# A change to a kernel

A Trainium2 kernel in Tile. Each change is traced through the code before it is run; then its result is given, and at the end why.

## The inputs

From the reference program:

~~~python
D_MODEL = 1024
BATCH = 1
SEQ = 512
DEPTH = 2
CHUNK = 64
MEM_LEN = 256
POOL_GROUPS = 4
POOL_WINDOWS = (2, 4, 8, 16)
POOL_WIDTH = D_MODEL // 2
POOL_GC = POOL_WIDTH // POOL_GROUPS
N_HEADS = 8
HEAD_DIM = 64
ATTN_WIDTH = N_HEADS * HEAD_DIM
IDX_HEADS = 8
IDX_DIM = 64
TOPK_MAX = 256
Q_BLOCK = 128
ATTN_SCALE = HEAD_DIM ** -0.5
IDX_W_SCALE = (IDX_DIM ** -0.5) * (IDX_HEADS ** -0.5)
MEM_HEADS = 4
MEM_HEAD_DIM = 128
MEM_WIDTH = MEM_HEADS * MEM_HEAD_DIM
MEM_SCALE = MEM_HEAD_DIM ** -0.5
N_BRANCH = 3
REL_BUCKETS = 32
REL_MAX_DIST = 1024
EPS = 1e-6
NEG = -1e30
IN_SPLITS = (POOL_WIDTH, POOL_WIDTH,
             ATTN_WIDTH, ATTN_WIDTH, ATTN_WIDTH, ATTN_WIDTH,
             IDX_HEADS * IDX_DIM, IDX_DIM, IDX_HEADS,
             MEM_WIDTH, MEM_WIDTH,
             N_BRANCH * D_MODEL)
IN_COLS = sum(IN_SPLITS)
kernel_name = "hybrid_pool_dsa_mem_gated_trunk"
_drawn_inputs = setup_inputs
def setup_inputs(seed: int = 0) -> dict:
    key = jax.random.key(seed)
    ks = jax.random.split(key, 14)
    f32 = jnp.float32
    nrm = lambda k, shape, scale: jax.random.normal(k, shape, f32) * scale
    return {
        "x": nrm(ks[0], (BATCH, SEQ, D_MODEL), 1.0),
        "mem": nrm(ks[1], (BATCH, MEM_LEN, D_MODEL), 1.0),
        "norm_g": 1.0 + nrm(ks[2], (DEPTH, D_MODEL), 0.02),
        "w_in": nrm(ks[3], (DEPTH, D_MODEL, IN_COLS), D_MODEL ** -0.5),
        "pool_w": nrm(ks[4], (DEPTH, POOL_GROUPS, POOL_GC, POOL_GC), POOL_GC ** -0.5),
        "pool_scale": 1.0 + nrm(ks[5], (DEPTH, POOL_WIDTH), 0.02),
        "mem_norm_g": 1.0 + nrm(ks[6], (DEPTH, D_MODEL), 0.02),
        "w_mem_kv": nrm(ks[7], (DEPTH, D_MODEL, 2 * MEM_WIDTH), D_MODEL ** -0.5),
        "w_branch": nrm(ks[8], (DEPTH, N_BRANCH, POOL_WIDTH, D_MODEL), POOL_WIDTH ** -0.5),
        "w_out": nrm(ks[9], (DEPTH, D_MODEL, D_MODEL), D_MODEL ** -0.5),
        "rel_bias": nrm(ks[10], (REL_BUCKETS, N_HEADS), 0.5),
        "final_g": 1.0 + nrm(ks[11], (D_MODEL,), 0.02),
    }
def setup_inputs(seed=0):
    import zlib
    import numpy as np
    out = dict(_drawn_inputs(seed))
    spreads = {}
    factors = {'norm_g': 3.569, 'pool_scale': 6.372, 'mem_norm_g': 8.0, 'final_g': 2.829}
    for name, (base, spread) in spreads.items():
        noise = np.random.default_rng([zlib.crc32(name.encode()), seed]).standard_normal(out[name].shape)
        drawn = base * np.exp(spread * noise) if base else spread * noise
        out[name] = __import__('jax').numpy.asarray(drawn.astype(out[name].dtype))
    for name, factor in factors.items():
        out[name] = (out[name] * factor).astype(out[name].dtype)
    return out
~~~

## The kernel

This version passes the check below.

~~~python
from contextlib import ExitStack
import numpy as np
import concourse.bass as bass
import concourse.tile as tile
from concourse import mybir
from concourse.masks import make_identity
from concourse._compat import with_exitstack
F32 = mybir.dt.float32
F32R = mybir.dt.float32r
AF = mybir.ActivationFunctionType
ALU = mybir.AluOpType
AX = mybir.AxisListType
PSUM = bass.MemoryType.PSUM
DRAM = bass.MemoryType.DRAM
P = 128
D = 1024
S = 512
M = 256
DEPTH = 2
KT = D // P
H = 8
DH = 64
MH = 4
TOPK = 128
NQ = S // P
EPS = 1e-6
NEG = -1e30
TAKEN = -3e38
ATTN_SCALE = 64 ** -0.5
IDX_W_SCALE = (64 ** -0.5) * (8 ** -0.5)
MEM_SCALE = 128 ** -0.5
NREL = 640
C_PU, C_PZ, C_AQ, C_AK, C_AV, C_AZ = 0, 512, 1024, 1536, 2048, 2560
C_IQ, C_IK, C_MQ, C_MZ, C_G = 3072, 3584, 3656, 4168, 4680
TILED = (("iq", C_IQ, 4), ("mq", C_MQ, 4), ("pu", C_PU, 4), ("aq", C_AQ, 4), ("ak", C_AK, 4),
         ("mz", C_MZ, 4), ("pz", C_PZ, 4), ("az", C_AZ, 4), ("g0", C_G, 8), ("g1", C_G + 1024, 8),
         ("g2", C_G + 2048, 8))
TILE_AT = {}
_n = 0
for _name, _c, _k in TILED:
    TILE_AT[_name] = _n
    _n += _k
N_TILED = _n
G_NORM, G_MEM, G_POOL, G_FINAL = 0, 8, 16, 40
@with_exitstack
def kernel_body(
    ctx: ExitStack,
    tc: tile.TileContext,
    xT: bass.AP,
    memT: bass.AP,
    small: bass.AP,
    w_tiled: bass.AP,
    w_idx: bass.AP,
    w_av: bass.AP,
    w_pool: bass.AP,
    w_mk: bass.AP,
    w_mv: bass.AP,
    w_br: bass.AP,
    w_out: bass.AP,
    rel_bias: bass.AP,
    onehot: bass.AP,
    out: bass.AP,
):
    nc = tc.nc
    V, A, G, T = nc.vector, nc.scalar, nc.gpsimd, nc.tensor
    cpool = ctx.enter_context(tc.tile_pool(name="cpool", bufs=1))
    keep = ctx.enter_context(tc.tile_pool(name="keep", bufs=1))
    wpool = ctx.enter_context(tc.tile_pool(name="wpool", bufs=3))
    work = ctx.enter_context(tc.tile_pool(name="work", bufs=2))
    dram = ctx.enter_context(tc.tile_pool(name="dram", bufs=1, space=DRAM))
    psum = ctx.enter_context(tc.tile_pool(name="psum", bufs=1, space=PSUM))
    count = [0]
    on_pe, on_pool, on_act, on_dve, on_sp = [], [], [], [], []
    def matmul(*a, **kw):
        on_pe[:] = [T.matmul(*a, **kw)]
    def behind_pe():
        return tc.issue_after(on_pe[0].ins)
    def nm(base):
        count[0] += 1
        return f"{base}_{count[0]}"
    N_S2 = 56
    SH1, PUMP1, PUMP2 = 0, 2, 9
    IQ_AT = (2, 3)
    MS = (2, 4, 5)
    def s2(base, dt=F32, shape=(P, S)):
        return work.tile(list(shape), dt, tag="s2", name=nm(base), bufs=N_S2)
    def wide(base):
        return work.tile([P, 1280], F32, tag="wide", name=nm(base), bufs=3)
    def small_tile(base, shape, dt=F32, bufs=6):
        return work.tile(list(shape), dt, tag=base, name=nm(base), bufs=bufs)
    PSUM_BUFS = {"pj": 3, "at": 2, "tr": 2, "pv": 1}
    def bank(tag, shape=(P, S)):
        return psum.tile(list(shape), F32, tag=tag, name=nm(tag), bufs=PSUM_BUFS[tag])
    def pj():
        return bank("pj")
    ident = cpool.tile([P, P], F32, tag="ident", name="ident")
    make_identity(nc, ident)
    ones = cpool.tile([P, 1], F32, tag="ones", name="ones")
    G.memset(ones, 1.0)
    mhalf = cpool.tile([P, 4], F32, tag="mhalf", name="mhalf")
    G.memset(mhalf, -0.5)
    warm = cpool.tile([P, 4], F32, tag="warm", name="warm")
    mask0 = cpool.tile([P, P], F32, tag="mask0", name="mask0")
    G.memset(mask0, 0.0)
    G.memset(mask0[0:64, 64:128], NEG)
    gains = cpool.tile([P, 48], F32, tag="gains", name="gains")
    edge = cpool.tile([P, 4, 16], F32, tag="edge", name="edge")
    for g in range(4):
        w = 2 << g
        for t in range(16):
            G.memset(edge[:, g, t:t + 1], float(np.float32(w) / np.float32(min(t + 1, w))))
    h_hi = [keep.tile([P, S], F32R, tag=f"hh{k}", name=f"hh{k}") for k in range(KT)]
    h_lo = [keep.tile([P, S], F32R, tag=f"hl{k}", name=f"hl{k}") for k in range(KT)]
    mem_row = cpool.tile([P, M], F32, tag="mem_row", name="mem_row")
    mem_col = cpool.tile([P, 4], F32, tag="mem_col", name="mem_col")
    pool_share = [0, 0]
    def sub_lo(out_lo, src, hi):
        pool_share[0] += pool_share[1]
        eng = V
        if pool_share[0] >= 4:
            pool_share[0] -= 4
            eng = G
        eng.tensor_sub(out_lo, src, hi)
    def split(hi, lo, src):
        A.copy(hi, src)
        return V.tensor_sub(lo, src, hi)
    def split_scaled(hi, lo, src, scale):
        on_act[:] = [A.mul(hi, src, scale)]
        return V.scalar_tensor_tensor(lo, src, scale, hi.bitcast(F32), op0=ALU.mult, op1=ALU.subtract)
    def chunk(src, n=1024, eng=None):
        raw = wpool.tile([P, 1024], F32, tag="wraw", name=nm("wraw"), bufs=3)
        nc.sync.dma_start(raw[:, :n], src)
        hi = wpool.tile([P, 1024], F32R, tag="whi", name=nm("whi"), bufs=3)
        lo = wpool.tile([P, 1024], F32R, tag="wlo", name=nm("wlo"), bufs=3)
        A.copy(hi[:, :n], raw[:, :n])
        if eng is None:
            sub_lo(lo[:, :n], raw[:, :n], hi[:, :n])
        else:
            eng.tensor_sub(lo[:, :n], raw[:, :n], hi[:, :n])
        return hi, lo
    def mm3(ps, w_hi, w_lo, r_hi, r_lo, start, stop):
        matmul(ps, w_hi, r_hi, start=start, stop=False)
        matmul(ps, w_hi, r_lo, start=False, stop=False)
        matmul(ps, w_lo, r_hi, start=False, stop=stop)
    def mm3v(ps, t_hi, t_lo, w_hi, w_lo, start, stop):
        matmul(ps, t_hi, w_hi, start=start, stop=False)
        matmul(ps, t_hi, w_lo, start=False, stop=False)
        matmul(ps, t_lo, w_hi, start=False, stop=stop)
    def project(c, r_hi, r_lo, nk=KT, off=0, m=P, c0=0, n=S, out=None):
        hi, lo = c
        ps = pj() if out is None else out
        for k in range(nk):
            a = slice(off + k * m, off + k * m + m)
            mm3(ps[:m, :n], hi[:, a], lo[:, a], r_hi[k][:, c0:c0 + n], r_lo[k][:, c0:c0 + n],
                k == 0, k == nk - 1)
        return ps
    def tiled(l, name, i, c0=0, n=S, out=None):
        return project(chunk(w_tiled[l, TILE_AT[name] + i]), h_hi, h_lo, c0=c0, n=n, out=out)
    def square_sums(col, sq, nb, start, stop):
        for b in range(nb):
            matmul(col[:, b:b + 1], sq[:, b * P:(b + 1) * P], ones, start=start and b == 0, stop=stop,
                     skip_group_check=True)
    def rstd_cols(col, nb, r):
        v = small_tile("rs_v", [P, 4])
        V.tensor_scalar(v[:, :nb], col[:, :nb], 1.0 / D, EPS, op0=ALU.mult, op1=ALU.add)
        on_pool[:] = [G.tensor_tensor(r[:, :nb], v[:, :nb], mhalf[:, :nb], op=ALU.pow)]
    def spread(r, nb):
        pb = bank("at")
        for b in range(nb):
            matmul(pb[:, b * P:(b + 1) * P], r[:, b:b + 1].to_broadcast([P, P]), ident,
                     start=True, stop=True)
        return pb
    def norm_add(sums, k, xk, n=S, apart=KT - 1):
        sq = s2("sq")[:, :n]
        on_act[:] = [A.activation(sq, xk, AF.Square)]
        last = on_act[0]
        if k not in (0, apart):
            last = V.tensor_add(sums[0], sums[0], sq)
        else:
            sums.append(sq)
        return last
    def norm_cols(sums, nb=NQ):
        col = bank("tr")
        for i, sq in enumerate(sums):
            square_sums(col, sq, nb, i == 0, i == len(sums) - 1)
        r = small_tile("rs_r", [P, 4])
        rstd_cols(col, nb, r)
        return r
    def norm_x(l, x, pb):
        for k in range(KT):
            hf = s2("hf")
            g = 20 * l + G_NORM + k
            V.scalar_tensor_tensor(hf, x[k], gains[:, g:g + 1], pb, op0=ALU.mult, op1=ALU.mult)
            A.copy(h_hi[k], hf)
            V.tensor_sub(h_lo[k], hf, h_hi[k])
    def load_mem(ks=range(0, KT, 2)):
        ms = []
        for k in ks:
            t = s2("mem", shape=(P, 2, M))
            on_sp[:] = [nc.sync.dma_start(t, memT[k * P:(k + 2) * P, :].rearrange("(a p) m -> p a m", p=P))]
            ms.append(t)
        return ms
    def mem_parts(l, m, k):
        hi = s2("memh", F32R, (P, 2, M))
        lo = s2("meml", F32R, (P, 2, M))
        for a in range(2):
            g = 20 * l + G_MEM + k + a
            on_dve[:] = [split_scaled(hi[:, a, :], lo[:, a, :], m[:, a, :], gains[:, g:g + 1])]
        return [hi[:, 0, :], hi[:, 1, :]], [lo[:, 0, :], lo[:, 1, :]]
    def mem_k(l, h, mh, ml, c, banks):
        if h % 2 == 0:
            banks.append(pj())
        project(c, mh, ml, n=M, out=banks[-1][:, h % 2 * M:h % 2 * M + M])
    def mem_k_norm(banks):
        fs = []
        for ps in banks:
            fs.append(s2("mkf", shape=(P, 2, M)))
            V.tensor_mul(fs[-1], ps.rearrange("p (a m) -> p a m", a=2),
                         mem_row[:, None, :].to_broadcast([P, 2, M]))
        return fs
    def mem_k_end(fs):
        mk = []
        for f in fs:
            hi = s2("mkh", F32R, (P, 2, M))
            lo = s2("mkl", F32R, (P, 2, M))
            split(hi, lo, f)
            mk += [(hi[:, 0, :], lo[:, 0, :]), (hi[:, 1, :], lo[:, 1, :])]
        return mk
    def mem_v(l, c, b, mh, ml, part, pv):
        hi, lo = part
        for a in range(2):
            k = 2 * c + a
            w = slice(a * 512, a * 512 + 512)
            tk = slice(b * P, b * P + P)
            mm3v(pv[b], mh[k][:, tk], ml[k][:, tk], hi[:, w], lo[:, w], k == 0, k == KT - 1)
    def mem_v_end(pv):
        mv = []
        for b in range(2):
            hi = s2("mvh", F32R)
            lo = s2("mvl", F32R)
            split_scaled(hi, lo, pv[b], mem_col[:, b:b + 1])
            mv.append((hi, lo))
        return mv
    nc.scalar.dma_start(gains, small)
    A.activation(warm, mhalf, AF.Square)
    raw, hi, lo = (wpool.tile([P, 1024], t, tag=g, name=nm(g), bufs=3)
                   for t, g in ((F32, "wraw"), (F32R, "whi"), (F32R, "wlo")))
    mem0, mh, ml = [], [], []
    for i in range(2):
        c = slice(i * 512, (i + 1) * 512)
        mem0 += load_mem((4 * i,))
        nc.sync.dma_start(raw[:, c], w_mk[0, 0, :, c])
        mem0 += load_mem((4 * i + 2,))
        for k in (4 * i, 4 * i + 2):
            a, b = mem_parts(0, mem0[k // 2], k)
            mh += a
            ml += b
            if k == 4 * i:
                A.copy(hi[:, c], raw[:, c])
                V.tensor_sub(lo[:, c], raw[:, c], hi[:, c])
    first = [(hi, lo)]
    with tc.issue_after(on_sp[0].ins), tc.issue_after(on_act[0].ins), tc.issue_after(on_dve[0].ins):
        first += [chunk(w_mk[0, 1], eng=V)]
    sq = []
    for k in range(0, KT, 2):
        sq.append(s2("sq", shape=(P, 2, M)))
        G.tensor_mul(sq[-1], mem0[k // 2], mem0[k // 2])
        if k > 0:
            G.tensor_add(sq[0], sq[0], sq[-1])
    x = [s2("x") for _ in range(KT)]
    def load_x(*ks):
        for k in ks:
            last = nc.sync.dma_start(x[k], xT[k * P:(k + 1) * P, :])
        return tc.issue_after(last.ins)
    sums = []
    with load_x(0, 1):
        first.append(chunk(w_mk[0, 2], eng=V))
        behind = load_x(2, 3, 4)
    for k in range(3):
        norm_add(sums, k, x[k])
    with behind, tc.issue_after(on_act[0].ins):
        first.append(chunk(w_mk[0, 3], eng=V))
        behind = load_x(5, 6, 7)
    for k in range(3, 7):
        last = norm_add(sums, k, x[k])
    norm_add(sums, 7, x[7])
    banks, pv = [], [pj(), bank("pv")]
    mem_k(0, 0, mh, ml, first[0], banks)
    for h in (1, 2):
        with behind_pe():
            mem_k(0, h, mh, ml, first[h], banks)
    with behind_pe():
        col = bank("tr")
        for a in range(2):
            square_sums(col, sq[0][:, a, :], 2, a == 0, a == 1)
    with behind, tc.issue_after(last.ins), tc.issue_after(on_act[0].ins):
        rstd_cols(col, 2, mem_col)
        parts_v = [chunk(w_mv[0, c], eng=V) for c in range(2)]
    with behind_pe():
        mem_k(0, 3, mh, ml, first[3], banks)
    with behind_pe():
        r = norm_cols(sums)
    with behind_pe():
        mem_v(0, 0, 0, mh, ml, parts_v[0], pv)
    with behind_pe():
        pb = spread(r, NQ)
    with behind_pe():
        V.tensor_copy(mem_row, spread(mem_col, 2)[:, :M])
    with behind_pe():
        mem_v(0, 0, 1, mh, ml, parts_v[0], pv)
    mkf = mem_k_norm(banks)
    with tc.issue_after(on_pool[0].ins):
        parts_v += [chunk(w_mv[0, c], eng=G) for c in (2, 3)]
    with behind_pe():
        for c in range(1, 4):
            for b in range(2):
                mem_v(0, c, b, mh, ml, parts_v[c], pv)
    norm_x(0, x, pb)
    mk = mem_k_end(mkf)
    mv = mem_v_end(pv)
    bias_one = dram.tile([H, NREL], F32, name="bias_one")
    bias_row = dram.tile([H, P, NREL], F32, name="bias_row")
    x1 = dram.tile([D, S], F32, name="x1")
    def bias_heads():
        oh = wide("oh")[:32, :NREL]
        br = wide("br")[:H, :NREL]
        rb = small_tile("rb", [32, H], bufs=1)
        nc.sync.dma_start(oh, onehot)
        nc.sync.dma_start(rb, rel_bias)
        for i in range(2):
            c = slice(i * 320, (i + 1) * 320)
            ps = bank("at")
            matmul(ps[:H, :320], rb, oh[:, c], start=True, stop=True)
            A.copy(br[:, c], ps[:H, :320])
        nc.sync.dma_start(bias_one, br)
    def bias_rows():
        for h in range(H):
            nc.sync.dma_start(bias_row[h], bass.AP(tensor=bias_one.tensor, offset=bias_one.offset + h * NREL,
                                                   ap=[[0, P], [1, NREL]]))
    def rel_tile(h):
        e = s2("rel")
        nc.sync.dma_start(e, bass.AP(tensor=bias_row.tensor, offset=bias_row.offset + h * P * NREL + 127,
                                     ap=[[NREL - 1, P], [1, 512]]))
        return e
    background = []
    def pump(n, behind):
        n = min(n, len(background))
        if n:
            with tc.issue_after(behind.ins):
                for _ in range(n):
                    background.pop(0)()
    for l in range(DEPTH):
        pool_share[1] = 1
        ps = project(chunk(w_idx[l], 8 * 72, eng=G), h_hi, h_lo, m=72)
        ik_hi = s2("ikh", F32R)
        ik_lo = s2("ikl", F32R)
        for o in (0, 64):
            A.copy(ik_hi[o:o + 64, :], ps[0:64, :])
            V.tensor_sub(ik_lo[o:o + 64, :], ps[0:64, :], ik_hi[0:64, :])
        iw_row = s2("iwr")
        A.mul(iw_row[0:8, :], ps[64:72, :], IDX_W_SCALE)
        iw = small_tile("iw", [P, 3, 8], bufs=2)
        pt = bank("tr")
        for b in range(3):
            T.transpose(pt[:, b * 8:b * 8 + 8], iw_row[0:8, (b + 1) * P:(b + 2) * P], ident[0:8, 0:8])
        V.tensor_copy(iw.rearrange("p a b -> p (a b)"), pt[:, :24])
        def stack_pair(ps, n, scale=None):
            out2 = []
            for e in range(2):
                t = s2("stk", F32R)
                a, b = slice(64 * e, 64 * e + 64), slice(64 - 64 * e, 128 - 64 * e)
                if scale is None:
                    A.copy(t[a, :n], ps[a, :n])
                    V.tensor_sub(t[b, :n], ps[a, :n], t[a, :n])
                else:
                    A.mul(t[a, :n], ps[a, :n], scale)
                    V.scalar_tensor_tensor(t[b, :n], ps[a, :n], scale, t[a, :n].bitcast(F32),
                                           op0=ALU.mult, op1=ALU.subtract)
                out2.append(t)
            return out2
        iq = []
        for i in range(4):
            iq += stack_pair(tiled(l, "iq", i, c0=P, n=S - P, out=bank("at") if i in IQ_AT else None), S - P)
        vt = []
        pv = [pj(), pj(), pj(), bank("pv")]
        def values(c, i, part):
            hi, lo = part
            b, a = divmod(i, 2)
            k = 2 * c + a
            w = slice(a * 512, a * 512 + 512)
            tk = slice(b * P, b * P + P)
            mm3v(pv[b], h_hi[k][:, tk], h_lo[k][:, tk], hi[:, w], lo[:, w], k == 0, k == KT - 1)
        score = {}
        def index_score(qb, h):
            n = (qb + 1) * P
            if h == 0:
                score[qb] = s2("acc")
            acc = score[qb][:, :n]
            ps = bank("at")
            q = iq[h][:, (qb - 1) * P:qb * P]
            matmul(ps[:, :n], q, ik_hi[:, :n], start=True, stop=False)
            matmul(ps[:, :n], q, ik_lo[:, :n], start=False, stop=True)
            r = s2("relu")
            A.activation(r[:, :n], ps[:, :n], AF.Relu)
            w = iw[:, qb - 1, h:h + 1]
            if h == 0:
                V.tensor_scalar(acc, r[:, :n], w, None, op0=ALU.mult)
            else:
                V.scalar_tensor_tensor(acc, r[:, :n], w, acc, op0=ALU.mult, op1=ALU.add)
            if h == 7:
                G.memset(acc[0:64, n - 64:n], NEG)
        part = chunk(w_av[l, 0])
        for i in range(8):
            values(0, i, part)
        if l == 0:
            bias_heads()
        for qb in range(1, NQ):
            part = chunk(w_av[l, qb])
            for h in range(8):
                index_score(qb, h)
                values(qb, h, part)
        for b in range(NQ):
            t2 = []
            for g in range(2):
                t = s2("v", F32R, (P, 4, P))
                src = pv[b][:, g * 256:(g + 1) * 256].rearrange("p (h d) -> p h d", d=DH)
                A.copy(t[:, :, 0:64], src)
                V.tensor_sub(t[:, :, 64:128], src, t[:, :, 0:64])
                t2.append(t)
            vt.append(t2)
        def topk_round(qb, r):
            n = (qb + 1) * P
            a = score[qb]
            m8 = small_tile("m8", [P, 8])
            V.max(m8, a[:, :n])
            V.match_replace(out=a[:, :n], in_to_replace=m8, in_values=a[:, :n], imm_value=TAKEN)
        def mask_of(qb):
            n = (qb + 1) * P
            a = score[qb]
            V.tensor_scalar(a[:, :n], a[:, :n], TAKEN, NEG, op0=ALU.not_equal, op1=ALU.mult)
            G.memset(a[0:64, n - 64:n], NEG)
        for r in range(TOPK // 8):
            for qb in (1, 2, 3):
                background.append(lambda qb=qb, r=r: topk_round(qb, r))
        for qb in (1, 2, 3):
            background.append(lambda qb=qb: mask_of(qb))
        def to_keys(col_of, kb, qbs, col0, hi, lo):
            pt = bank("tr")
            for i, qb in enumerate(qbs):
                T.transpose(pt[:, i * P:(i + 1) * P], col_of(qb, kb), ident)
            n = len(qbs) * P
            A.copy(hi[:, col0:col0 + n], pt[:, :n])
            V.tensor_sub(lo[:, col0:col0 + n], pt[:, :n], hi[:, col0:col0 + n])
        def parts(base):
            return (work.tile([P, 1408], F32R, tag="pth", name=nm(base + "h"), bufs=2),
                    work.tile([P, 1408], F32R, tag="ptl", name=nm(base + "l"), bufs=2))
        y, yh, yl = {}, {}, {}
        mqs, pms, mps = {}, {}, {}
        def mq_tile(h):
            hi = s2("mqh", F32R)
            lo = s2("mql", F32R)
            mqs[h] = hi, lo
            return split(hi, lo, tiled(l, "mq", h, out=bank("at") if h == 0 else None))
        def mem_soft(h):
            mq_hi, mq_lo = mqs.pop(h)
            st = small_tile("mst", [P, 4, 4], bufs=4)
            pms[h] = []
            for g in range(2):
                ps = bank("at")
                for a in range(2):
                    tk = slice((2 * g + a) * P, (2 * g + a + 1) * P)
                    o = ps[:, a * M:(a + 1) * M]
                    matmul(o, mq_hi[:, tk], mk[h][0], start=True, stop=False)
                    matmul(o, mq_hi[:, tk], mk[h][1], start=False, stop=False)
                    matmul(o, mq_lo[:, tk], mk[h][0], start=False, stop=True)
                V.tensor_reduce(st[:, 0, 2 * g:2 * g + 2], ps.rearrange("p (a m) -> p a m", a=2),
                                op=ALU.max, axis=AX.X)
                V.tensor_scalar(st[:, 1, 2 * g:2 * g + 2], st[:, 0, 2 * g:2 * g + 2], -MEM_SCALE, None,
                                op0=ALU.mult)
                pp = s2("pm")
                for a in range(2):
                    i = 2 * g + a
                    A.activation(pp[:, a * M:(a + 1) * M], ps[:, a * M:(a + 1) * M], AF.Exp,
                                 bias=st[:, 1, i:i + 1], scale=MEM_SCALE, accum_out=st[:, 2, i:i + 1])
                V.reciprocal(st[:, 3, 2 * g:2 * g + 2], st[:, 2, 2 * g:2 * g + 2])
                for a in range(2):
                    i = 2 * g + a
                    V.tensor_scalar(pp[:, a * M:(a + 1) * M], pp[:, a * M:(a + 1) * M],
                                    st[:, 3, i:i + 1], None, op0=ALU.mult)
                    pms[h].append(pp[:, a * M:(a + 1) * M])
        def mem_turn(h):
            pm = pms.pop(h)
            hi, lo = parts("pm")
            for mb in range(2):
                to_keys(lambda qb, kb: pm[qb][:, kb * P:(kb + 1) * P], mb, range(NQ), mb * S, hi, lo)
            mps[h] = hi, lo
        def mem_mix(h):
            hi, lo = mps.pop(h)
            ps = bank("pv")
            for mb in range(2):
                w = slice(h * P, h * P + P)
                c = slice(mb * S, mb * S + S)
                mm3(ps, mv[mb][0][:, w], mv[mb][1][:, w], hi[:, c], lo[:, c], mb == 0, mb == 1)
            t = s2("ym")
            A.copy(t, ps)
            y["m", h] = t
        pw = s2("pw", shape=(P, 4, P))
        nc.sync.dma_start(pw, w_pool[l].rearrange("p (g d) -> p g d", g=4))
        pw_hi = s2("pwh", F32R, (P, 4, P))
        pw_lo = s2("pwl", F32R, (P, 4, P))
        A.copy(pw_hi, pw)
        G.tensor_sub(pw_lo, pw, pw_hi)
        pools, pls = {}, {}
        def pool_tile(g):
            ps = tiled(l, "pu", g)
            u = wide("pu")
            G.memset(u[:, 0:16], 0.0)
            A.copy(u[:, 16:16 + S], ps)
            uw = s2("uw")
            A.mul(uw, ps, float(2 << g))
            cur = u
            step = 1
            for i in range(g + 1):
                nxt = wide("ps")
                if i < g:
                    G.memset(nxt[:, 0:16], 0.0)
                G.tensor_add(nxt[:, 16:16 + S], cur[:, 16:16 + S], cur[:, 16 - step:16 + S - step])
                cur = nxt
                step *= 2
            G.tensor_mul(cur[:, 16:32], cur[:, 16:32], edge[:, g, :])
            d = s2("pd")
            G.tensor_sub(d, cur[:, 16:16 + S], uw)
            pools[g] = d
        def pool_split(g):
            hi = s2("plh", F32R)
            lo = s2("pll", F32R)
            pls[g] = hi, lo
            split_scaled(hi, lo, pools.pop(g), 1.0 / (2 << g))
        def pool_mix(g):
            hi, lo = pls.pop(g)
            ps = bank("pv")
            mm3(ps, pw_hi[:, g, :], pw_lo[:, g, :], hi, lo, True, True)
            t = s2("yp")
            A.mul(t, ps, gains[:, 20 * l + G_POOL + g:20 * l + G_POOL + g + 1])
            y["p", g] = t
        def z_tile(b, i):
            ps = tiled(l, b + "z", i)
            t = s2("z")
            A.activation(t, ps, AF.Tanh, scale=0.5)
            V.scalar_tensor_tensor(t, t, 1.0, ps, op0=ALU.add, op1=ALU.mult)
            V.tensor_mul(t, t, y.pop((b, i)))
            yh[b, i] = s2("yh", F32R)
            yl[b, i] = s2("yl", F32R)
            return split_scaled(yh[b, i], yl[b, i], t, 0.5)
        acc, gate = {}, {}
        mg_hi, mg_lo = {}, {}
        def gate_tile(bi, j):
            ps = tiled(l, f"g{bi}", j)
            s = s2("sg")
            A.activation(s, ps, AF.Tanh, scale=0.5)
            gate[bi, j] = s
        def branch_tile(bi, jp):
            b = "pam"[bi]
            c = chunk(w_br[l, bi, jp])
            for a in range(2):
                j = 2 * jp + a
                s = gate.pop((bi, j))
                ps = project(c, [yh[b, i] for i in range(4)], [yl[b, i] for i in range(4)], nk=4, off=a * 512)
                last = V.scalar_tensor_tensor(s, s, 1.0, ps, op0=ALU.add, op1=ALU.mult)
                if j not in acc:
                    acc[j] = s
                else:
                    G.tensor_add(acc[j], acc[j], s)
            return last
        def merge(j):
            mg_hi[j] = s2("mgh", F32R)
            mg_lo[j] = s2("mgl", F32R)
            split_scaled(mg_hi[j], mg_lo[j], acc[j], 0.5)
        def branch_units(bi):
            out = []
            for jp in range(4):
                out += [lambda j=2 * jp + a: gate_tile(bi, j) for a in range(2)]
                out.append(lambda jp=jp: branch_tile(bi, jp))
            return out
        qs, khs, kls = {}, {}, {}
        def q_pair(i):
            qs[2 * i], qs[2 * i + 1] = stack_pair(tiled(l, "aq", i), S, ATTN_SCALE)
        def k_pair(i):
            ps = tiled(l, "ak", i)
            for e in range(2):
                kh = s2("kh", F32R)
                kl = s2("kl", F32R)
                a, b = slice(64 * e, 64 * e + 64), slice(64 - 64 * e, 128 - 64 * e)
                A.copy(kh[a, :], ps[a, :])
                A.copy(kh[b, :], ps[a, :])
                V.tensor_sub(kl[a, :], ps[a, :], kh[a, :])
                V.tensor_sub(kl[b, :], ps[a, :], kh[a, :])
                khs[2 * i + e], kls[2 * i + e] = kh, kl
        probs, pts = {}, {}
        Q_COL = (0, 128, 384, 768)
        def bias_of(h):
            rel = rel_tile(h)
            p = wide("p")
            for qb in range(NQ):
                n = (qb + 1) * P
                mb = mask0 if qb == 0 else score[qb]
                G.tensor_add(p[:, Q_COL[qb]:Q_COL[qb] + n], rel[:, 512 - n:512], mb[:, :n])
            probs[h] = p
        def soft(h, qbs):
            p = probs[h]
            st = small_tile("ast", [P, 3, 4], bufs=6)
            for qb in qbs:
                n = (qb + 1) * P
                nn = max(n, 256)
                ps = bank("at")
                q = qs[h][:, qb * P:(qb + 1) * P]
                matmul(ps[:, :nn], q, khs[h][:, :nn], start=True, stop=False)
                matmul(ps[:, :nn], q, kls[h][:, :nn], start=False, stop=True)
                pq = p[:, Q_COL[qb]:Q_COL[qb] + n]
                V.tensor_tensor_reduce(out=pq, in0=ps[:, :n], in1=pq, op0=ALU.add, op1=ALU.min,
                                       scale=-1.0, scalar=3e38, accum_out=st[:, 0, qb:qb + 1])
                A.activation(pq, pq, AF.Exp, bias=st[:, 0, qb:qb + 1], scale=-1.0,
                             accum_out=st[:, 1, qb:qb + 1])
                V.reciprocal(st[:, 2, qb:qb + 1], st[:, 1, qb:qb + 1])
                V.tensor_scalar(pq, pq, st[:, 2, qb:qb + 1], None, op0=ALU.mult)
        KEY_COL = (0, 512, 896, 1152)
        def turn(h, kbs):
            p = probs[h]
            if h not in pts:
                pts[h] = parts("pt")
                for t in pts[h]:
                    G.memset(t[:, 1152:1280].bitcast(F32), 0.0)
            hi, lo = pts[h]
            def col_of(qb, kb):
                c = Q_COL[qb] + kb * P
                return p[:, c:c + P]
            for kb in kbs:
                to_keys(col_of, kb, range(kb, NQ), (0, 512, 896, 1280)[kb], hi, lo)
        def mix(h):
            hi, lo = pts.pop(h)
            ps = bank("pv")
            e = h % 2
            for kb in range(NQ):
                q0 = min(kb, 2) * P
                w = vt[kb][h // 4][:, h % 4, :]
                for part in (hi, lo):
                    matmul(ps[:, q0:S], w, part[:, KEY_COL[kb]:KEY_COL[kb] + S - q0],
                             start=kb == 0 and part is hi, stop=kb == NQ - 1 and part is lo)
            if e == 0:
                y["a", h // 2] = s2("ya")
            t = s2("yt")
            a, b = slice(64 * e, 64 * e + 64), slice(64 - 64 * e, 128 - 64 * e)
            A.copy(t[a, :], ps[b, :])
            V.tensor_add(y["a", h // 2][a, :], ps[a, :], t[a, :])
        pool_share[1] = SH1
        units, after = [], {}
        for i in range(4):
            units += [lambda i=i: mq_tile(i), lambda i=i: pool_tile(3 - i)]
            for n, f in ((MS[0], lambda i=i: mem_soft(i)), (MS[1], lambda i=i: mem_turn(i)), (MS[2], lambda i=i: mem_mix(i)),
                         (4, lambda i=i: pool_split(3 - i)), (6, lambda i=i: pool_mix(3 - i))):
                after.setdefault(2 * i + n, []).append(f)
        units += [lambda b=b, i=i: z_tile(b, 3 - i if b == "p" else i) for b in "mp" for i in range(4)]
        for n, u in enumerate(units):
            for f in after.get(n, ()):
                f()
            last = u()
            if last:
                pump(PUMP1, last)
        if l == 0:
            bias_rows()
        for f in branch_units(0):
            last = f()
            if last:
                pump(PUMP2, last)
        q_pair(0)
        k_pair(0)
        while background:
            background.pop(0)()
        bias_of(0)
        pool_share[1] = 0
        fill = branch_units(2)
        def filler(i, pair):
            if i % 2 == 0 and i < 6:
                pair(i // 2 + 1)
            elif fill:
                fill.pop(0)()
        for i in range(H + 1):
            if i < H:
                soft(i, (0, 1))
                if i + 1 < H:
                    bias_of(i + 1)
            filler(i, q_pair)
            if i < H:
                soft(i, (2, 3))
            if i > 1:
                mix(i - 2)
            if i > 0:
                turn(i - 1, (0, 1))
            filler(i, k_pair)
            if i > 0:
                turn(i - 1, (2, 3))
        filler(H + 1, None)
        mix(H - 1)
        while fill:
            fill.pop(0)()
        for i in range(4):
            z_tile("a", i)
        if l + 1 < DEPTH:
            mh, ml = [], []
            for i, m in enumerate(load_mem()):
                a, b = mem_parts(l + 1, m, 2 * i)
                mh += a
                ml += b
        for jp in range(4):
            for a in range(2):
                gate_tile(1, 2 * jp + a)
            branch_tile(1, jp)
            for a in range(2):
                merge(2 * jp + a)
        x = []
        sums, first = [], []
        src = xT if l == 0 else x1
        for j in range(KT):
            x.append(s2("x"))
            nc.sync.dma_start(x[j], src[j * P:(j + 1) * P, :])
        mg = [mg_hi[k] for k in range(KT)], [mg_lo[k] for k in range(KT)]
        if l + 1 < DEPTH:
            for j in range(KT):
                ps = project(chunk(w_out[l, j]), *mg)
                V.tensor_add(x[j], x[j], ps)
                nc.scalar.dma_start(x1[j * P:(j + 1) * P, :], x[j])
                norm_add(sums, j, x[j], apart=None)
            banks = []
            mem_k(l + 1, 0, mh, ml, chunk(w_mk[l + 1, 0], eng=G), banks)
            c1, c2 = (chunk(w_mk[l + 1, h], eng=G) for h in (1, 2))
            with behind_pe():
                r = norm_cols(sums)
            with behind_pe():
                mem_k(l + 1, 1, mh, ml, c1, banks)
            with behind_pe():
                pb = spread(r, NQ)
            norm_x(l + 1, x, pb)
            mem_k(l + 1, 2, mh, ml, c2, banks)
            mem_k(l + 1, 3, mh, ml, chunk(w_mk[l + 1, 3], eng=G), banks)
            mk = mem_k_end(mem_k_norm(banks))
            pv = [pj(), bank("pv")]
            for c in range(4):
                part = chunk(w_mv[l + 1, c], eng=G)
                for b in range(2):
                    mem_v(l + 1, c, b, mh, ml, part, pv)
            mv = mem_v_end(pv)
    sums = {0: [], 1: []}
    def last_tile(j, c, halves):
        c0, n = halves[0] * 256, len(halves) * 256
        ps = project(c, *mg, c0=c0, n=n)
        xj = x[j][:, c0:c0 + n]
        V.tensor_add(xj, xj, ps[:, :n])
        for i in halves:
            norm_add(sums[i], counts[i], x[j][:, i * 256:i * 256 + 256], 256)
            counts[i] += 1
        A.mul(xj, xj, gains[:, G_FINAL + j:G_FINAL + j + 1])
    def finish(half, r):
        c = slice(half * 256, half * 256 + 256)
        pb = spread(r, 2)
        if half == 0:
            pbs = s2("pbs")
            A.copy(pbs[:, :256], pb[:, :256])
        for k in (0, 2, 6, 4):
            o = s2("o", shape=(P, 2, 256))
            for a in range(2):
                if k == 6 and half == 0:
                    G.tensor_mul(o[:, a, :], x[k + a][:, c], pbs[:, :256])
                else:
                    V.tensor_mul(o[:, a, :], x[k + a][:, c], pb[:, :256])
            nc.sync.dma_start(out[k * P:(k + 2) * P, c].rearrange("(a p) t -> p a t", p=P), o)
    counts = [0, 0]
    for j in range(KT - 3):
        last_tile(j, chunk(w_out[l, j]), (0, 1))
    tail = [(j, chunk(w_out[l, j])) for j in range(KT - 3, KT)]
    for j, c in tail:
        last_tile(j, c, (0,))
    last_tile(*tail[2], (1,))
    r = norm_cols(sums[0], 2)
    last_tile(*tail[1], (1,))
    finish(0, r)
    last_tile(*tail[0], (1,))
    finish(1, norm_cols(sums[1], 2))
def _bucket_onehot():
    rel = np.arange(NREL) - 511
    n = np.abs(rel)
    large = 8 + (np.log(np.maximum(n, 1).astype(np.float32) / np.float32(8)) / np.float32(np.log(128.0))
                 * np.float32(8)).astype(np.int32)
    b = np.where(rel > 0, 16, 0) + np.where(n < 8, n, np.minimum(large, 15))
    return (np.arange(32)[:, None] == b[None, :]).astype(np.float32)
def kernel(x, mem, norm_g, w_in, pool_w, pool_scale, mem_norm_g, w_mem_kv, w_branch, w_out, rel_bias,
           final_g):
    import concourse.bacc as bacc
    from concourse.bass_utils import run_bass_kernel_spmd
    def arr(a):
        return np.ascontiguousarray(np.asarray(a))
    x, mem, norm_g, w_in, pool_w, pool_scale, mem_norm_g, w_mem_kv, w_branch, w_out, rel_bias, final_g = (
        np.asarray(a) for a in (x, mem, norm_g, w_in, pool_w, pool_scale, mem_norm_g, w_mem_kv, w_branch,
                                w_out, rel_bias, final_g))
    L = DEPTH
    def cols(w, c, n, k):
        t = w[:, :, c:c + n * P].reshape(L, k, P, n, P).transpose(0, 3, 2, 1, 4)
        return t.reshape(L, n, P, k * P)
    def rows(w):
        return w.reshape(L, 4, 2, P, 512).transpose(0, 1, 3, 2, 4).reshape(L, 4, P, 1024)
    def per_part(g):
        return g.reshape(-1, P).T
    arrays = {
        "xT": arr(x[0].T),
        "memT": arr(mem[0].T),
        "small": arr(np.concatenate(
            [per_part(g) for l in range(L) for g in (norm_g[l], mem_norm_g[l], pool_scale[l])]
            + [per_part(final_g)], axis=1)),
        "w_tiled": arr(np.concatenate([cols(w_in, c, n, KT) for _, c, n in TILED], axis=1)),
        "w_idx": arr(w_in[:, :, C_IK:C_IK + 72].reshape(L, KT, P, 72).transpose(0, 2, 1, 3).reshape(L, P, KT * 72)),
        "w_av": arr(rows(w_in[:, :, C_AV:C_AV + 512])),
        "w_pool": arr(pool_w.transpose(0, 2, 1, 3).reshape(L, P, 512)),
        "w_mk": arr(cols(w_mem_kv, 0, 4, KT)),
        "w_mv": arr(rows(w_mem_kv[:, :, 512:])),
        "w_br": arr(w_branch.reshape(L, 3, 4, P, 4, 2, P).transpose(0, 1, 4, 3, 5, 2, 6).reshape(L, 3, 4, P, 1024)),
        "w_out": arr(cols(w_out, 0, 8, KT)),
        "rel_bias": arr(rel_bias),
        "onehot": _bucket_onehot(),
    }
    nc = bacc.Bacc("TRN2", target_bir_lowering=False, num_devices=1, dynamic_dma_scratch_size=1024)
    args = [nc.dram_tensor(f"in_{n}", a.shape, mybir.dt.from_np(a.dtype), kind="ExternalInput").ap()
            for n, a in arrays.items()]
    out = nc.dram_tensor("out_T", (D, S), F32, kind="ExternalOutput").ap()
    with tile.TileContext(nc) as tc:
        kernel_body(tc, *args, out)
    r = run_bass_kernel_spmd(nc, [{f"in_{n}": a for n, a in arrays.items()}], core_ids=[0])
    return np.ascontiguousarray(r.results[0]["out_T"].T)[None]
~~~

## The check

Each version is built for the chip and then run in the instruction-level simulator with its race detector on. The run must end, and the outputs must be finite and agree with the reference within bounds. A version can fail by a data race, a semaphore race, a deadlock, NaN or inf, wrong values, a read of memory that it has not written, or a refusal by the build. The simulator fills memory that was never written with NaN and refuses most reads of bytes that still belong to an earlier tile. Tile gives a tile its slot at its first write; tiles of one tag take their slots in the order in which the code first writes them, while other ready work may be reordered; a deadlock over slots is found when the kernel is built. The race detector takes semaphore waits and drains, with what follows from them, as order. Queue order serves between TensorE's matmuls and transposes, except in the row-tile case below; on another engine it does not order a compute instruction's write after an earlier compute instruction's read, whatever the distance. It also counts as data races, when nothing orders them, two engines on one PSUM bank and 32-partition quadrant, reads included; two matmuls from different row tiles of one tiling mode into one bank and quadrant; and two Pool instructions in which different Q7 cores both read or both write the same 16 partitions, the cores being counted from each operand's start partition. A wait on an engine's compute instruction covers its earlier compute instructions. Most reads of SBUF or PSUM bytes last written under another tensor's name are refused, padding included.

## Change 1, to the kernel above

~~~diff
--- before.py
+++ after.py
@@ -78,7 +78,8 @@
     def nm(base):
         count[0] += 1
         return f"{base}_{count[0]}"
-    N_S2 = 56
+    N_S2 = 46
+    N_D = 4
     SH1, PUMP1, PUMP2 = 0, 2, 9
     IQ_AT = (2, 3)
     MS = (2, 4, 5)
@@ -128,15 +129,22 @@
         on_act[:] = [A.mul(hi, src, scale)]
         return V.scalar_tensor_tensor(lo, src, scale, hi.bitcast(F32), op0=ALU.mult, op1=ALU.subtract)
     def chunk(src, n=1024, eng=None):
-        raw = wpool.tile([P, 1024], F32, tag="wraw", name=nm("wraw"), bufs=3)
+        raw = wpool.tile([P, 1024], F32, tag="wraw", name=nm("wraw"), bufs=2)
         nc.sync.dma_start(raw[:, :n], src)
-        hi = wpool.tile([P, 1024], F32R, tag="whi", name=nm("whi"), bufs=3)
-        lo = wpool.tile([P, 1024], F32R, tag="wlo", name=nm("wlo"), bufs=3)
+        hi = wpool.tile([P, 1024], F32R, tag="whi", name=nm("whi"), bufs=2)
+        lo = wpool.tile([P, 1024], F32R, tag="wlo", name=nm("wlo"), bufs=2)
         A.copy(hi[:, :n], raw[:, :n])
         if eng is None:
             sub_lo(lo[:, :n], raw[:, :n], hi[:, :n])
         else:
             eng.tensor_sub(lo[:, :n], raw[:, :n], hi[:, :n])
+        return hi, lo
+    def chunk_dma(src, n=1024):
+        hi = wpool.tile([P, 1024], F32R, tag="dhi", name=nm("dhi"), bufs=N_D)
+        lo = wpool.tile([P, 1024], F32R, tag="dlo", name=nm("dlo"), bufs=N_D)
+        G.dma_start(hi[:, :n], src)
+        A.mul(lo[:, :n], hi[:, :n].bitcast(F32), -1.0)
+        G.dma_start(lo[:, :n], src, accum_op=ALU.add)
         return hi, lo
     def mm3(ps, w_hi, w_lo, r_hi, r_lo, start, stop):
         matmul(ps, w_hi, r_hi, start=start, stop=False)
@@ -155,7 +163,7 @@
                 k == 0, k == nk - 1)
         return ps
     def tiled(l, name, i, c0=0, n=S, out=None):
-        return project(chunk(w_tiled[l, TILE_AT[name] + i]), h_hi, h_lo, c0=c0, n=n, out=out)
+        return project(chunk_dma(w_tiled[l, TILE_AT[name] + i]), h_hi, h_lo, c0=c0, n=n, out=out)
     def square_sums(col, sq, nb, start, stop):
         for b in range(nb):
             matmul(col[:, b:b + 1], sq[:, b * P:(b + 1) * P], ones, start=start and b == 0, stop=stop,
@@ -243,7 +251,7 @@
         return mv
     nc.scalar.dma_start(gains, small)
     A.activation(warm, mhalf, AF.Square)
-    raw, hi, lo = (wpool.tile([P, 1024], t, tag=g, name=nm(g), bufs=3)
+    raw, hi, lo = (wpool.tile([P, 1024], t, tag=g, name=nm(g), bufs=2)
                    for t, g in ((F32, "wraw"), (F32R, "whi"), (F32R, "wlo")))
     mem0, mh, ml = [], [], []
     for i in range(2):
@@ -351,7 +359,7 @@
                     background.pop(0)()
     for l in range(DEPTH):
         pool_share[1] = 1
-        ps = project(chunk(w_idx[l], 8 * 72, eng=G), h_hi, h_lo, m=72)
+        ps = project(chunk_dma(w_idx[l], 8 * 72), h_hi, h_lo, m=72)
         ik_hi = s2("ikh", F32R)
         ik_lo = s2("ikl", F32R)
         for o in (0, 64):
@@ -409,13 +417,13 @@
                 V.scalar_tensor_tensor(acc, r[:, :n], w, acc, op0=ALU.mult, op1=ALU.add)
             if h == 7:
                 G.memset(acc[0:64, n - 64:n], NEG)
-        part = chunk(w_av[l, 0])
+        part = chunk_dma(w_av[l, 0])
         for i in range(8):
             values(0, i, part)
         if l == 0:
             bias_heads()
         for qb in range(1, NQ):
-            part = chunk(w_av[l, qb])
+            part = chunk_dma(w_av[l, qb])
             for h in range(8):
                 index_score(qb, h)
                 values(qb, h, part)
~~~

### Trace

1. The diff, hunk by hunk.
- Hunk 1: `N_S2` goes from 56 to 46 slots of tag `s2`; new constant `N_D = 4`.
- Hunk 2: `chunk` tags `wraw`, `whi`, `wlo` go from 3 to 2 slots. New `chunk_dma`: tags `dhi`, `dlo` ([128,1024] F32R, 4 slots each), a GpSimd DMA into `hi`, `A.mul` into `lo`, and an accumulating GpSimd DMA into `lo`.
- Hunk 3: `tiled` uses `chunk_dma` for all 56 tiled chunks per layer.
- Hunk 4: the prologue's `raw, hi, lo` get `bufs=2`.
- Hunk 5: `w_idx` goes through `chunk_dma` with n=576.
- Hunk 6: the four `w_av` chunks go through `chunk_dma`.

2. SBUF space, KiB per partition. Before: `s2` 56×2=112, `wraw/whi/wlo` 9×4=36, total 148. After: 46×2=92, 6×4=24, `dhi/dlo` 8×4=32, total 148. The sum is unchanged.

3. Legality of `chunk_dma`. The Trainium skill, "DMA: Bandwidth & Descriptors", states that cast and accumulate belong to GpSimd DMAs and that a float32r destination always casts. Both DMAs are on `G` and both targets are SBUF, so the engine is legal. The kernel is built with `dynamic_dma_scratch_size=1024` and issued no GpSimd DMA before. Whether that ring holds these descriptors, and whether cast and accumulate combine in one DMA, the Trainium skill does not say.

4. Order and values in `chunk_dma`. DMA 1 writes `hi[:, :n]`, `A.mul` reads it and writes `lo[:, :n]`, and DMA 2 reads and writes `lo[:, :n]`. These are tile dependencies under the same names, over the same `:n` columns, so the accumulate never meets unwritten bytes. For n=576, `project` reads `k*72` up to 7×72+72=576, inside the written range. The result is lo = src − hi, provided the accumulate adds before rounding to float32r; the printed lines do not show that.

5. Two slots of `whi/wlo` in the prologue. Do too many chunks have to be live together? First writes run: first[0] (slot A), first[1] (B), first[2], first[3], `parts_v[0..3]`.
- first[2] needs first[0] released, which happens after `mem_k(0, 0, ...)`. That reads only `mh, ml, first[0]` and a `pj` bank, so it can run.
- first[3] needs first[1] released by `mem_k(0, 1, ...)`. TensorE order is mem_k 0, 1, 2, `col`, mem_k 3, `norm_cols`. None of the first three needs first[3].
- The `with behind, tc.issue_after(on_act[0].ins)` edges place a chunk behind earlier x loads and squares. `load_x(2, 3, 4)` and `load_x(5, 6, 7)` sit inside those blocks, so they follow earlier loads, not the chunk's slot.
- `parts_v[0]` needs first[2] free (mem_k 2) and `parts_v[1]` needs first[3] free (mem_k 3). Both precede `mem_v(0, 0, 0)` on TensorE.
- `parts_v[2]` needs `parts_v[0]` free, after `mem_v(0, 0, 1)`. `parts_v[3]` needs `parts_v[1]` free, after c=1 for both b, which precedes c=3 in the loop.
No cycle arises here.

6. The layer boundary, l=0. `chunk(w_mk[1, 0])` is followed by c1 and c2. c2 needs chunk 0 released by `mem_k(l + 1, 0, ...)`, which comes first. Chunk 3 needs c1 released by `mem_k(l + 1, 1, ...)`. The `w_out` and `w_mv` chunks are each finished before the next but one, so two slots serve.

7. The tail after the layer loop.
`tail = [(j, chunk(w_out[l, j])) for j in range(KT - 3, KT)]` gives j=5, 6, 7, three `whi` and three `wlo` tiles on two slots each.
- Readers of chunk 5: `last_tile(5, c, (0,))` and `last_tile(*tail[0], (1,))`.
- Readers of chunk 6: `last_tile(6, c, (0,))` and `last_tile(*tail[1], (1,))`.
- Chunk 7's `A.copy(hi...)` needs a slot, so chunk 5 or 6 must first finish both halves.
In code order both half-1 reads come after both reads of chunk 7. Can Tile move one of them ahead?

8. First test: data dependencies. `counts` is 5 after the first loop. For half 1, `tail[2]` gets k=5, `tail[1]` k=6 and `tail[0]` k=7. With `apart=7`, k=5 and k=6 do `V.tensor_add(sums[0], sums[0], sq)` in order. That chain binds the adds, not the matmuls, and the chunk is released by its matmuls alone. No `behind_pe()` wraps these calls. Data alone does not close the cycle.

9. Second test: first-write order in tag `pj`. `last_tile` calls `project(c, *mg, c0=c0, n=n)` with no `out`, so `ps = pj()`, first written by the first matmul of `mm3`. The code writes these tiles in this order:
- T1: (5, half 0), reads chunk 5.
- T2: (6, half 0), reads chunk 6.
- T3: (7, half 0), reads chunk 7.
- T4: (7, half 1), reads chunk 7.
- T5: (6, half 1), reads chunk 6.
- T6: (5, half 1), reads chunk 5.
Tiles of one tag are first written in code order, so T5 and T6 cannot start before T3. T3's first matmul reads chunk 7's `hi`. That tile needs a `whi` slot, and the two slots are held by chunk 5 until T6 and chunk 6 until T5. The cycle is T3 → slot for chunk 7 → release of chunk 5 or 6 → T6 or T5 → T3. No schedule breaks it. With three slots, as in the passing code, all three chunks are resident and the cycle does not exist.

10. `dhi/dlo` with four slots. In `tiled` each chunk is read by one `project` directly after it is loaded. Each `w_av` part is read by eight `values` calls before the next part is loaded. At most one chunk has to be live, so four slots cannot block.

11. `s2` at 46 slots. During attention with l=0, tiles that must be live include `vt` 8, `score` 3, `acc` 8, `yh/yl` of "m" up to 8, `qs/khs/kls` about 6 to 12, `y["a"]` up to 4, plus gates and transients. That is near 40 to 46. Before `w_out`: `mh/ml` 8, `mg` 16 and `x` 8 make 32, plus a few. A second slot deadlock is possible here and would fall in the same class.

12. Weighing. The cycle of step 9 holds on every schedule and is found when the kernel is built, before any simulation, so it comes ahead of the value question of step 4. The only competitor is a refusal of the casting or accumulating GpSimd DMA while the code is traced (step 3), which the printed lines do not establish. The forecast is a deadlock over the `whi/wlo` slots at `tail`.

Verdict before the run: it deadlocks (chance of passing: 4 in 100).

### Result

The version deadlocked.

~~~text
DeadlockException: Deadlock detected!
Tile whi_1622_9000 (needed by I-9002, InstTensorCopy from kernel.py::136) is waiting for a slot of tag 'whi' of pool 'wpool' (bufs=2); all of that tag's slots are held by whi_1616_8988, whi_1619_8994.
If the tiles on a line above must be live at the same time, raise bufs= for their tag or give some of them another tag.
  line 841, in kernel: with tile.TileContext(nc) as tc:
~~~

## Trying a fix

Step 9 found this fault: `whi_1622_9000` is chunk 7's `hi`, and `whi_1616_8988` and `whi_1619_8994`, chunks 5 and 6, hold both slots left by `bufs=2`. The repair needs three resident chunks; `dhi/dlo` already has four slots, costing no SBUF.

~~~diff
--- before.py
+++ after.py
@@ -785,5 +785,5 @@
     for j in range(KT - 3):
         last_tile(j, chunk(w_out[l, j]), (0, 1))
-    tail = [(j, chunk(w_out[l, j])) for j in range(KT - 3, KT)]
+    tail = [(j, chunk_dma(w_out[l, j])) for j in range(KT - 3, KT)]
     for j, c in tail:
         last_tile(j, c, (0,))
~~~

Three tail chunks fit four `dhi/dlo` slots, whose earlier users are all projected before the tail, so the cycle is gone and the space total stays 148 KiB. The deadlock hid the run itself: whether the casting and accumulating DMAs give `lo` = src − hi accurately is still open, as it was for every `tiled` chunk. A slot fault in `s2` seems less likely, since the message names only `whi`. A pass is somewhat likelier than a failure. Chance of passing: 62 in 100.

The patched version passed the check.

The pass confirms that three tail chunks fit `dhi/dlo` and that 46 slots of `s2` suffice; the simulator's bounds also accept the casting and accumulating DMAs, though the patched version was not run on a chip. The patch cures the fault for the check. "The repair needs three resident chunks" holds only for the printed order: reading chunk 5's second half before chunk 7's load would need two. In the tail the cast to `hi` and the subtraction move from compute engines to GpSimd DMAs; of the split, `chunk_dma` leaves only the `A.mul` on a compute engine.

## Why change 1 failed

The deciding rule is Tile's: a tile takes its slot at its first write, and tiles of one tag are first written in code order. Here that rule binds the consumers' tag `pj` as well as `whi`. The message shows only the slot wait, so the `pj` link rests on the code. In the passing kernel `bufs=3` kept all three chunks of `tail` resident, so the same order was harmless.

On a chip. The build stops while the instructions are being ordered, so no program exists and nothing reaches a chip.

The trace in hindsight. Step 9 decided it, set up by step 7. Step 5 has one false line: "`load_x(2, 3, 4)` and `load_x(5, 6, 7)` sit inside those blocks". The first sits inside `with load_x(0, 1):`, and only the second is under `with behind`.

The doubts of step 3 are settled for the build and the simulator: the patched version keeps the casting and accumulating GpSimd DMAs and passes. On step 4 the pass shows only that the values meet the bounds; it does not show directly that the accumulate adds before it rounds. That settles nothing for the chip. The patched version keeps `N_S2 = 46` and passes, so the second slot deadlock that step 11 held possible does not occur.

To carry over. When a change lowers `bufs` of a tag, find every place that writes a further tile of that tag before the last use of the earlier ones, as `tail` does. Count how many must be live together, given the data dependencies, the added ordering edges and the code order of first writes, both in that tag and in the tags that its consumers write.
